# A change to a kernel

A Trainium2 kernel in raw Bass. Each change is traced through the code before it is run; then its result is given, and at the end why.

## The inputs

From the reference program:

~~~python
D_MODEL = 1024
BATCH = 1
SEQ = 1024
DEPTH = 1
CHUNK = 64
N_MIXERS = 3
N_HEADS = 16
HEAD_DIM = D_MODEL // N_HEADS
Q_BLOCK = 128
SG_CHUNK = 128
SG_WIDTH = D_MODEL
SG_GROUPS = 8
SG_GROUP_DIM = SG_WIDTH // SG_GROUPS
CONV_WIDTH = 31
D_FF = 4 * D_MODEL
N_A = (DEPTH + 2) // N_MIXERS
N_B = (DEPTH + 1) // N_MIXERS
N_C = DEPTH // N_MIXERS
EPS = 1e-6
D_MIX = D_MODEL
D_POOL = D_MIX // 4
POOL_WINDOWS = (2, 4, 8, 16)
N_POOL_GROUPS = len(POOL_WINDOWS)
POOL_GROUP = D_POOL // N_POOL_GROUPS
D_RWKV = D_MIX - D_POOL
HEAD_SIZE = 64
N_RWKV_HEADS = D_RWKV // HEAD_SIZE
D_DECAY_LORA = 64
D_AAA_LORA = 64
D_GATE_LORA = 128
D_RWKV_IN = 3 * D_RWKV + D_DECAY_LORA + D_AAA_LORA + D_GATE_LORA
D_IN = D_POOL + D_RWKV_IN
N_GROUPS = 4
EXPERTS_PER_GROUP = 8
N_EXPERTS = N_GROUPS * EXPERTS_PER_GROUP
TOP_K = 2
D_EXPERT = D_MODEL // 4
ROW_BLOCK = 128
LN_EPS = 1e-5
LNX_EPS = 64e-5
DEEPNORM_ALPHA = (2.0 * DEPTH) ** 0.25
DEEPNORM_BETA = (8.0 * DEPTH) ** -0.25
def setup_inputs(seed=0):
    out = dict(first_inputs(seed))
    for name, value in second_inputs(seed + 1).items():
        if name != "x":
            out[name + "_2"] = value
    return out
def setup_inputs(seed=0):
    import zlib
    import numpy as np
    out = dict(_drawn_inputs(seed))
    spreads = {}
    factors = {'norm_mix': 4.219,
     'fox_q_norm': 5.695,
     'fox_k_norm': 6.257,
     'a0_2': 4.622,
     'k_k_2': 23.644,
     'k_a_2': 3.193,
     'lnx_b_2': 28.92,
     'ln1_b_2': 3.768,
     'router_group_b_2': 4.998,
     'router_expert_b_2': 7.635,
     'ln2_b_2': 5.52,
     'w_up_2': 4.148,
     'lnx_g_2': 3.401}
    for name, (base, spread) in spreads.items():
        noise = np.random.default_rng([zlib.crc32(name.encode()), seed]).standard_normal(out[name].shape)
        drawn = base * np.exp(spread * noise) if base else spread * noise
        out[name] = __import__('jax').numpy.asarray(drawn.astype(out[name].dtype))
    for name, factor in factors.items():
        out[name] = (out[name] * factor).astype(out[name].dtype)
    return out
~~~

## The kernel

This version passes the check below. Parts that the changes do not touch are left out, as marked.

~~~python
from contextlib import ExitStack
import concourse.bass as bass
from concourse import mybir
F32 = mybir.dt.float32
BF16 = mybir.dt.bfloat16
I32 = mybir.dt.int32
U32 = mybir.dt.uint32
ALU = mybir.AluOpType
ACT = mybir.ActivationFunctionType
AX = mybir.AxisListType
P = 128
S = 1024
D = 1024
TT = S // P
# ... lines 15 to 18 left out
QKV = 3 * D
# ... lines 20 to 23 left out
    def __init__(self, nc, tag):
        self.nc, self.tag, self.stack = nc, tag, ExitStack()
# ... lines 26 to 30 left out
    def sb(self, name, shape, dt=F32):
        return self.stack.enter_context(self.nc.sbuf_tensor(f"{self.tag}_{name}", shape, dt))
    def ps(self, name, shape, dt=F32):
        return self.stack.enter_context(self.nc.psum_tensor(f"{self.tag}_{name}", shape, dt))
    def sem(self, name):
        handle = self.stack.enter_context(self.nc.semaphore(f"{self.tag}_{name}"))
        USED.append(handle)
        return handle
# ... lines 39 to 53 left out
    ident = scope.sb("ident", [P, P])
    ones = scope.sb("ones", [P, P])
    cumul = scope.sb("cumul", [P, P])
# ... lines 57 to 80 left out
        last = nc.tensor.matmul(pmod[:, m:m + 1], lhsT=acc[m // KT][:, (m % KT) * P:(m % KT + 1) * P],
                                rhs=ones[:, 0:1], start=True, stop=True)
# ... lines 83 to 100 left out
        acc = main[:, 0:2, 2 * D:3 * D]
        cols_in = s.sem("cols_in")
        x_in = [s.sem("x_in0"), s.sem("x_in1")]
# ... lines 104 to 209 left out
def stage_qkv(nc, hT, wf, fb, wf_in, w_qkv, qk_gain, main, sums, ss, f_rows, gates, norm, gain):
    CHUNKS = QKV // QN
# ... lines 212 to 223 left out
        ps = s.ps("ps", [P, 8, NB])
# ... lines 225 to 231 left out
        gain_in, mm, taken, part, squared, summed = (s.sem(n) for n in "gain_in mm taken part squared summed".split())
# ... lines 233 to 237 left out
        steps = [(c, i, name) for c in range(CHUNKS) for i in range(4) for name in order(i)]
# ... lines 239 to 362 left out
                def gather(c, i):
                    dve.wait_ge(taken, 4 * c + i + 1)
                    add(c, i, "c11", block_of(c, i, "c11"), "m2", first_copy)
                    add(c, i, "u2", u2, "m6", first_copy)
                    dve.wait_ge(part, part_at(c, i, "u2"))
                    if c < NORMED:
                        reduce_squares(c, i, "c11")
                    add(c, i, "u3", u3, "m7", u2)
                    add(c, i, "u4", u2, "m5", u2)
                    dve.wait_ge(part, part_at(c, i, "u3"))
                    add(c, i, "c22", block_of(c, i, "c22"), "m5", u3)
                    add(c, i, "c21", block_of(c, i, "c21"), "m4", u3)
                    if c < NORMED:
                        reduce_squares(c, i, "c22")
                        reduce_squares(c, i, "c21")
                    dve.wait_ge(part, part_at(c, i, "u4"))
                    add(c, i, "c12", block_of(c, i, "c12"), "m3", u2)
                    if c < NORMED:
                        reduce_squares(c, i, "c12")
                    dve.wait_ge(part, part_at(c, i, "c12"))
# ... lines 383 to 448 left out
    def __init__(self):
        self.at = {}
# ... lines 451 to 459 left out
        p, pos = g // TT, g % TT
# ... lines 461 to 476 left out
def stage_attention(nc, x, xres, qkv, norm, gain, tail, f_rows, w_ada, w_o, silu, ada_acc, ident, ident16, future16):
    first = attention_turns()
    with Scope(nc, "att") as s:
# ... lines 480 to 505 left out
        with nc.Block() as block:
# ... lines 507 to 530 left out
            def _(pe):
# ... lines 532 to 540 left out
                def scores(g):
# ... lines 542 to 544 left out
                    for c in range(parts_of(g)):
# ... lines 546 to 550 left out
                        for h in range(2):
                            hp = slice(h * HD, (h + 1) * HD)
                            ins = nc.tensor.matmul(score[:, 2 * (m % 2) + h, 0:n * P].rearrange("p (a b) -> p a b", b=P),
# ... lines 554 to 572 left out
                def with_v(g):
                    p, pos, i = g // TT, g % TT, tile_of(g)
# ... lines 575 to 596 left out
                for g in range(STEPS):
                    p, pos = g // TT, g % TT
# ... lines 599 to 614 left out
            def _(dve):
# ... lines 616 to 641 left out
                def out_rows(p, half):
# ... lines 643 to 661 left out
                for g in range(STEPS):
                    p, pos = g // TT, g % TT
# ... lines 664 to 682 left out
            def _(act):
# ... lines 684 to 702 left out
                def exps(g, h):
                    p, pos, i = g // TT, g % TT, tile_of(g)
# ... lines 705 to 713 left out
                for g in range(STEPS):
                    p, pos = g // TT, g % TT
# ... lines 716 to 752 left out
def finish_pass(nc, dve, C, gate, xres, t1, ended, base, copied):
    m1, m5, m6, m7, m2, m4, m3 = (C[:, i, :] for i in range(7))
    done = [0]
# ... lines 756 to 759 left out
    def row(c, t, n, from_step):
        cs = slice(n * NB, (n + 1) * NB)
        dve.wait_ge(ended, from_step)
        scaled = step(nc.vector.tensor_tensor(c, c, gate[:, cs], ALU.mult))
# ... lines 764 to 793 left out
def stage_out_mlp(nc, main, tail, early, w1, w2, w_head, xres, ada_acc, b_ada, cols, modc, gates, ones, ident):
# ... lines 795 to 799 left out
    with Scope(nc, "mlp") as s:
# ... lines 801 to 805 left out
        ps = s.ps("ps", [P, 8, NB])
# ... lines 807 to 823 left out
        mm, gated, added = s.sem("mm"), s.sem("gated"), s.sem("added")
        sq_done, var_ok, root, rstd_ok, xn_done, turned, h_taken = (
            s.sem(n) for n in "sq_done var_ok root rstd_ok xn_done turned h_taken".split())
        x_turned, x_taken, head_in = s.sem("x_turned"), s.sem("x_taken"), s.sem("head_in")
        w1_in = [s.sem(f"w1_in{n}") for n in range(2)]
        w2_in = [s.sem(f"w2_in{n}") for n in range(4)]
        up, down, taken, part, squared = s.sem("up"), s.sem("down"), s.sem("taken"), s.sem("part"), s.sem("squared")
# ... lines 831 to 854 left out
        def slot(j):
# ... lines 856 to 870 left out
        with nc.Block() as block:
# ... lines 872 to 912 left out
            def _(pe):
# ... lines 914 to 989 left out
                def down_product(g, j, name):
# ... lines 991 to 995 left out
                    T, S = down_sum[j % 2][0:3], down_sum[j % 2][3]
# ... lines 997 to 1118 left out
            def _(dve):
                def sums_of(n):
                    A11, A12, A21, A22 = (w1s[:, n % 2, k0:k0 + HK, f * P:(f + 1) * P]
                                          for f, k0 in ((0, 0), (0, HK), (1, 0), (1, HK)))
                    S = [sums[n % 2][:, i, :].rearrange("p (k f) -> p k f", k=HK) for i in range(4)]
# ... lines 1124 to 1156 left out
                def gather(n, j):
                    dve.wait_ge(taken, n + 1)
                    add(n, "u2", u2, "m6", first_copy)
                    dve.wait_ge(part, part_at(n, "u2"))
                    add(n, "u3", u3, "m7", u2)
                    add(n, "u4", u4, "m5", u2)
                    dve.wait_ge(part, part_at(n, "u3"))
                    add(n, "c22", c22, "m5", u3)
                    square(n, 2 * j + 1, QB, c22, "c22")
                    add(n, "c11", corner, "m2", first_copy)
                    square(n, 2 * j, 0, corner, "c11")
                    dve.wait_ge(squared, square_at(n, "c11"))
                    add(n, "c21", corner, "m4", u3)
                    square(n, 2 * j + 1, 0, corner, "c21")
                    dve.wait_ge(squared, square_at(n, "c21"))
                    add(n, "c12", corner, "m3", u4)
                    square(n, 2 * j, QB, corner, "c12")
                    dve.wait_ge(squared, square_at(n, "c12"))
                def down_sums(g, j, i, x):
                    at = FPAIRS * g + j
                    T, S = down_sum[j % 2][0:3], down_sum[j % 2][3]
# ... lines 1178 to 1291 left out
class Steps:
    def __init__(self, sem, names):
        self.sem, self.names = sem, names.split()
    def at(self, i, name):
        return i * len(self.names) + self.names.index(name) + 1
class Early:
    def __init__(self, scope, par_all):
        self.par_all = par_all
        self.ws = scope.sb("ws", [P, 3, KT, P])
        self.up = scope.sb("up", [P, 3, P])
        self.gains = scope.sb("gains", [P, PAIRS * P])
        self.cst = scope.sb("cst", [P, 4 + LEVELS + 1, WIN])
        self.head_of = scope.sb("head_of", [P, 2])
        self.keep = scope.sb("keep", [P, 2 * P])
def stage_pool(nc, main, tail, early, head_cols, pool_w, inv_count, lora_in, gate, xres, y_dram, ident, pre, A):
    PAD = 16
    LORA, POOLED = (3, 2), (1, 0)
    GROUP_ORDER = LORA + POOLED
    with Scope(nc, "pool") as s:
# ... lines 1311 to 1314 left out
        ps = s.ps("ps", [P, 8, NB])
        ws = early.rearrange("p (n k c) -> p n k c", n=4, k=KT)
# ... lines 1317 to 1319 left out
        acc = main[:, 6:8, 0:PAD + S]
# ... lines 1321 to 1323 left out
        mm, copied, cleared, ended = s.sem("mm"), s.sem("copied"), s.sem("cleared"), s.sem("ended")
        x_turned, x_taken, v, mapped, pooled, scaled, lora, bent = (
            s.sem(n) for n in "x_turned x_taken vector_step mapped pooled scaled lora bent".split())
        def place(half, n):
# ... lines 1328 to 1414 left out
                def done(ins):
                    step[0] += 1
                    ins.then_inc(v, 1)
                    dve.wait_ge(v, step[0])
# ... lines 1419 to 1460 left out
def stage_rwkv(nc, ps, main, tail, early, pre, w_rkv, lora_up, ln_rows, lora_in, w_mix, ident):
    UT = 2 * P
    UNITS = PAIRS * WPAIRS
    NW = UT // WIN
# ... lines 1465 to 1467 left out
    with Scope(nc, "rwkv") as s:
        ws, up, par_all, gains, cst, head_of, keep = pre.ws, pre.up, pre.par_all, pre.gains, pre.cst, pre.head_of, pre.keep
        xT, mixT = main[:, :, 2 * D:3 * D], main[:, :, 0:D]
# ... lines 1471 to 1533 left out
        def rows(e):
# ... lines 1535 to 1544 left out
        def each_unit(eng, body, around_last=None):
# ... lines 1546 to 1553 left out
        with nc.Block() as block:
# ... lines 1555 to 1917 left out
            def _(dve):
                tt, ts, stt = nc.vector.tensor_tensor, nc.vector.tensor_scalar, nc.vector.scalar_tensor_tensor
# ... lines 1920 to 1926 left out
                def body(q, col, new_pair, prev, win, nxt):
# ... lines 1928 to 1943 left out
                    def get(steps, unit, name, exists):
                        if exists:
                            wait(dve, steps, unit, name)
# ... lines 1947 to 2066 left out
def layer_norm_steps(nc, dve, src, stats, mv, g_row, b_row, n, done, root_ready, rooted):
# ... lines 2068 to 2072 left out
    done(nc.vector.reciprocal(mv[:, 2:3], mv[:, 2:3]))
# ... lines 2074 to 2076 left out
GROUPS = 4
PER_GROUP = 8
EXPERTS = GROUPS * PER_GROUP
D_EXP = D // 4
LOGITS = GROUPS + EXPERTS
MAX_MORE = S // P - 1
OVERFLOW = 2 * S // P - 1
BLOCKS = EXPERTS + OVERFLOW
# ... lines 2085 to 2106 stand in the diff
        ei = s.sb("ei", [P, 2, TT])
# ... lines 2108 to 2133 stand in the diff
                sp.dma_start(wr[:], w_router).then_inc(c_in, 16)
                sp.dma_start(br[:], b_router.partition_broadcast(P)).then_inc(c_in, 16)
                sp.dma_start(cnt[:], counts_in.partition_broadcast(P)).then_inc(c_in, 16)
                for n in range(AHEAD):
                    sp.dma_start(gu[n], w_gu[n]).then_inc(g_in, 16)
                    sp.dma_start(dn[n], w_d[n]).then_inc(g_in, 16)
                for t in range(TT):
                    sp.wait_ge(h_ready, t + 1)
                    sp.dma_start(h_dram[t * P:(t + 1) * P, :], hres[:, t, :]).then_inc(h_out, 16)
                sp.wait_ge(h_out, 16 * TT)
                sp.wait_ge(g_in, 32 * AHEAD)
            @block.tensor
            def _(pe):
# ... lines 2147 to 2151 left out
                def turn(t):
                    pe.wait_ge(h_ready, t + 1)
                    if t:
                        pe.wait_ge(taken, 2 * t)
# ... lines 2156 to 2159 left out
                def logits(t):
                    pe.wait_ge(taken, 2 * t + 2)
# ... lines 2162 to 2167 left out
                def count(t):
# ... lines 2169 to 2172 left out
                    last = nc.tensor.matmul(out, lhsT=cumul[:], rhs=both[:, t, :], start=True, stop=(t == 0))
                    if t:
                        last = nc.tensor.matmul(out, lhsT=ones[:], rhs=sums[:, t, :], start=False, stop=True)
                    if t == TT - 1:
# ... lines 2177 to 2182 stand in the diff
                        pe.wait_ge(mm_taken, t - 1)
                    mix(t, 0, range(KT))
                    mix(t, 1, range(0, 4))
                    turn(t - 1)
                    mix(t, 1, range(4, KT)).then_inc(mm, 1)
# ... lines 2188 to 2204 stand in the diff
                    act.wait_ge(turned, t + 1)
                    if t >= 2:
                        act.wait_ge(logit, t - 1)
                    for c in range(2):
                        nc.scalar.copy(hT[:, t % 2, 4 * c:4 * c + 4, :],
                                       ps[:, 4 + c, :].rearrange("p (k t) -> p k t", k=4)).then_inc(taken, 1)
# ... lines 2211 to 2216 left out
                act.wait_ge(exp_in, 2)
                nc.scalar.activation(gx[:], gx[:], ACT.Exp).then_inc(exps, 1)
                nc.scalar.activation(soft[:, 0, :], soft[:, 0, :], ACT.Exp).then_inc(exps, 1)
                act.wait_ge(exps, 2)
# ... lines 2221 to 2226 stand in the diff
                tt, ts, stt, red, ttr = (nc.vector.tensor_tensor, nc.vector.tensor_scalar, nc.vector.scalar_tensor_tensor,
                                         nc.vector.tensor_reduce, nc.vector.tensor_tensor_reduce)
                def done(ins):
                    step[0] += 1
                    ins.then_inc(v, 1)
                    dve.wait_ge(v, step[0])
                def normalise(t):
                    b = 2 * (t % 2)
                    h = hres[:, t, :]
                    dve.wait_ge(mm, t + 1)
# ... lines 2237 to 2240 left out
                    dve.sem_inc(h_ready, 1)
# ... lines 2242 to 2246 left out
                iota_g, iota_e, iota_p = cnt[:, IG:IG + GROUPS], cnt[:, IE:IE + EXPERTS], cnt[:, IOTA:IOTA + P]
                limits = cnt[:, IJ:IJ + MAX_MORE]
                def route(t):
# ... lines 2250 to 2252 left out
                    gl, el = lg[:, t, 0:GROUPS], lg[:, t, GROUPS:]
                    first_max(gl, iota_g, g4[:, 0, :], top[:, t, 0:1], top[:, t, 3:4], g4[:, 1, :])
                    done(ts(gx[:, t, :], gl, top[:, t, 0:1], None, ALU.subtract))
                    by_group = em[:].rearrange("p (g e) -> p g e", g=GROUPS)
                    done(tt(by_group, el.rearrange("p (g e) -> p g e", g=GROUPS),
                            g4[:, 1, :].unsqueeze(2).to_broadcast([P, GROUPS, PER_GROUP]), ALU.mult))
                    done(ts(g4[:, 2, :], g4[:, 1, :], -1.0, FAR, ALU.add, ALU.mult))
                    done(tt(by_group, by_group, g4[:, 2, :].unsqueeze(2).to_broadcast([P, GROUPS, PER_GROUP]), ALU.add))
                    first_max(em[:], iota_e, e32[:], top[:, t, 1:2], ei[:, 0, t:t + 1], oh[:, 0, t, :])
                    done(stt(out=em[:], in0=oh[:, 0, t, :], scalar=-3.0 * FAR, in1=em[:], op0=ALU.mult, op1=ALU.add))
# ... lines 2263 to 2281 stand in the diff
                done(nc.vector.memset(row[:, 2, :], 1.0))
                for t in range(TT):
                    normalise(t)
# ... lines 2285 to 2287 left out
                        route(t - 1)
                    if t >= 2:
                        find_slot(t - 2)
# ... lines 2291 to 2297 stand in the diff
                done(red(row[:, 1, :], more[:], AX.X, ALU.add))
# ... lines 2299 to 2307 stand in the diff
                done(tt(blk[:, 0], blk[:, 0], turns[:], ALU.add))
                done(tt(blk[:, 0], blk[:, 0], ei[:], ALU.subtract))
# ... lines 2310 to 2336 stand in the diff
        idx = s.sb("idx", [P, NW], I32)
        xT = s.sb("xT", [P, 2, KT, P])
        sil = s.sb("sil", [P, 2, D_EXP])
        hid = s.sb("hid", [P, 2, D_EXP])
        hT = s.sb("hT", [P, 2, 2, P])
        y = s.sb("y", [P, 2, D])
# ... lines 2343 to 2348 stand in the diff
        class Ring:
            pass
        pipe, more = Ring(), Ring()
        for ring, tag in ((pipe, "p"), (more, "o")):
# ... lines 2353 to 2359 stand in the diff
        r_in, g_in = s.sem("r_in"), [s.sem(f"g_in{n}") for n in range(RING)]
        weighed, scaled, summed, added, centre, squared, rooted, inverse, shifted, ready, stored = (s.sem(n) for n in (
# ... lines 2362 to 2367 stand in the diff
            def _(sp):
                def load(b, n):
                    sp.dma_start(gu[n], w_gu[b]).then_inc(w_in[n], 16)
                    sp.dma_start(dn[n], w_d[b]).then_inc(w_in[n], 16)
# ... lines 2372 to 2375 left out
                for n in range(2):
                    sp.dma_start(rows[:, n, :], ln_rows[n].partition_broadcast(P)).then_inc(r_in, 16)
                for n in range(2):
                    sp.sem_inc(w_in[n], 32)
                    sp.wait_ge(x_in[n], 16)
# ... lines 2381 to 2391 left out
                with sp.Fori(0, OVERFLOW) as b:
                    with sp.If(b < n_over):
                        e = sp.value_load(over[0:1, bass.ds(b, 1)], min_val=0, max_val=EXPERTS - 1)
                        sp.wait_ge(more.downed, b + 1)
                        sp.dma_start(gu[0], w_gu[e]).then_inc(o_w_in, 16)
                        sp.dma_start(dn[0], w_d[e]).then_inc(o_w_in, 16)
# ... lines 2398 to 2401 left out
                        sp.sem_inc(o_stored, 1)
                for t in range(TT):
                    sp.wait_ge(ready, t + 1)
                    sp.dma_start(out_rows[t * P:(t + 1) * P, :], hres[:, t, :]).then_inc(stored, 16)
                sp.wait_ge(stored, 16 * TT)
            @block.gpsimd
# ... lines 2408 to 2420 stand in the diff
                        pool.sem_inc(gate, 1)
                        gather(NW * j + n, n, bass.ds(NW * j + n, 1))
                pool.wait_ge(pipe.x_turned, EXPERTS)
                n_over = number_of_overflow(pool)
# ... lines 2425 to 2430 stand in the diff
                        pool.sem_inc(gate, 1)
                        nc.gpsimd.indirect_dma_start(out=xg[:, 0, :], out_offset=None, in_=h_dram,
                                                     in_offset=bass.IndirectOffsetOnAxis(ap=idx[:, 0:1], axis=0)
                                                     ).then_inc(o_x_in, 16)
                        pool.wait_ge(o_y_out, 16 * b + 16)
                        pool.sem_inc(gate, 1)
                for n in range(2):
                    pool.wait_ge(y_out[n], 16 * (EXPERTS // 2 + 1))
                pool.sem_inc(gate, 1)
                for t in range(TT):
                    if t >= RING:
                        pool.wait_ge(summed, t - RING + 1)
                    for c in range(2):
                        nc.gpsimd.indirect_dma_start(out=yg[:, t % RING, c, :], out_offset=None, in_=y_dram,
                                                     in_offset=bass.IndirectOffsetOnAxis(ap=dest[:, c, t:t + 1], axis=0)
                                                     ).then_inc(g_in[t % RING], 16)
            @block.tensor
            def _(pe):
# ... lines 2449 to 2468 left out
                def p_turn_x(b, n, turn):
                    pe.wait_ge(x_in[n], 16 * turn)
                    pe.wait_ge(pipe.x_taken, b + 1)
                    turn_x(pipe, b, n)
                def p_up(b, n, turn):
                    pe.wait_ge(w_in[n], 32 * turn)
                    pe.wait_ge(pipe.x_taken, b + 2)
# ... lines 2476 to 2495 left out
                pe.sem_inc(pipe.gated, 2)
                pe.sem_inc(pipe.h_turned, 2)
                pe.sem_inc(pipe.downed, 2)
                pe.sem_inc(more.downed, 1)
                pe.sem_inc(more.x_turned, 1)
# ... lines 2501 to 2510 left out
                for b in range(EXPERTS - NW, EXPERTS):
                    if b + 1 < EXPERTS:
                        p_up(b + 1, (b + 1) % NW, EXPERTS // NW)
                    p_turn_h(b, b % NW)
# ... lines 2515 to 2526 stand in the diff
                        up(more, b, 0)
                        pe.wait_ge(more.hidden, b + 1)
                        turn_h(more, b, 0)
                        pe.wait_ge(more.h_taken, b + 1)
                        down(more, b, 0)
                pe.wait_ge(weighed, 2 * TT)
                for t in range(TT):
                    weigh_rows(t)
            @block.scalar
            def _(act):
                def take_x(ring, b, n):
                    nc.scalar.copy(xT[:, n % 2, :, :].rearrange("p a b -> p (a b)"),
                                   px[:].rearrange("p a b -> p (a b)")).then_inc(ring.x_taken, 1)
# ... lines 2540 to 2555 left out
                act.sem_inc(pipe.x_taken, 1)
                act.sem_inc(pipe.y_taken_a, 1)
# ... lines 2558 to 2592 left out
            def _(dve):
# ... lines 2594 to 2613 left out
                def finish(t):
                    dve.wait_ge(rooted, t + 1)
                    nc.vector.reciprocal(mv[:, t, 3:4], mv[:, t, 3:4]).then_inc(inverse, 1)
                    dve.wait_ge(inverse, t + 1)
# ... lines 2618 to 2623 stand in the diff
                nc.vector.memset(eps[:], LN_EPS).then_inc(scaled, 1)
                for t in range(TT):
                    nc.vector.tensor_scalar(hres[:, t, :], hres[:, t, :], ALPHA, None, ALU.mult).then_inc(scaled, 1)
                dve.sem_inc(pipe.hidden, 2)
                dve.sem_inc(pipe.h_taken, 2)
                dve.sem_inc(pipe.y_taken_v, 1)
                dve.sem_inc(y_out[0], 16)
                dve.sem_inc(y_out[1], 16)
                dve.sem_inc(o_stored, 1)
# ... lines 2633 to 2638 left out
                        p_take_y(b, n, 2 * j + n // 2 + 1)
                for b in range(EXPERTS - NW, EXPERTS):
                    if b + 1 < EXPERTS:
# ... lines 2642 to 2647 stand in the diff
                    with dve.If(b < n_over):
                        dve.wait_ge(more.silu, b + 1)
                        hidden(more, b, 0)
# ... lines 2651 to 2657 left out
                for t in range(TT):
                    dve.wait_ge(summed, t + 1)
                    nc.vector.tensor_tensor_reduce(out=hres[:, t, :], in0=ps[:, 2 * (t % RING):2 * (t % RING) + 2, :].rearrange("p a b -> p (a b)"),
# ... lines 2661 to 2665 left out
                    if t >= 2:
                        dve.wait_ge(ready, t - 1)
# ... lines 2668 to 2672 left out
                dve.wait_ge(ready, TT)
def first_program(nc, A, scope, xres, f_rows, consts):
    ident, ones, cumul, ident16, future16 = consts
    main = scope.sb("main", [P, TT, QKV])
    gates = scope.sb("gates", [P, 2, D])
# ... lines 2678 to 2691 left out
    early = scope.sb("early", [P, 8 * NB])
    stage_out_mlp(nc, main, tail, early[:], A["w1"], A["w2"], A["w_head"], xres, ada_acc, A["b_ada"], cols, modc, gates, ones, ident)
    return main, tail, early[:], gates, norm[:]
def second_program(nc, A, scope, main, tail, early, gates, norm, xres, h_dram, y_dram, out_rows, consts):
    ident, ones, cumul = consts[:3]
    with Scope(nc, "mixing") as x:
        with Scope(nc, "pre") as p:
            pre = Early(p, norm.rearrange("p t h -> p (t h)")[:, 0:PAIRS * WPAIRS * NPAR])
            stage_pool(nc, main, tail, early, A["head_cols"], A["pool_w"], A["inv_count"], gates, gates[:, 1, :], xres, y_dram, ident, pre, A)
            ps = x.ps("ps", [P, 8, NB])
            stage_rwkv(nc, ps, main, tail, early, pre, A["w_rkv"], A["lora_up"], A["ln1"], gates, A["w_mix"], ident)
        dest = scope.sb("dest", [P, 2, TT], I32)
# ... lines 2704 to 2717 stand in the diff
    k, m = w.shape
    return w.reshape(k // P, P, m // n, n).transpose(2, 1, 0, 3)
def layouts_second(np, I):
# ... lines 2721 to 2724 left out
    head = np.concatenate([pool, rw[:, 3 * dr:]], axis=1)
# ... lines 2726 to 2757 left out
def layouts_third(np, I):
    gu = np.concatenate([I["exp_gate_2"][0], I["exp_up_2"][0]], axis=2)
    counts = np.concatenate([np.arange(GROUPS), np.arange(EXPERTS), np.arange(OVERFLOW), P * np.arange(1, MAX_MORE + 1),
# ... lines 2761 to 2785 left out
def kernel(**inputs):
# ... lines 2787 to 2789 left out
    I = {k: np.asarray(v) for k, v in inputs.items()}
    L = {**layouts_first(np, I), **layouts_second(np, I), **layouts_third(np, I)}
    nc = _bacc.Bacc("TRN2", target_bir_lowering=False, num_devices=1)
    arrays, A = {}, {}
    for name, a in L.items():
        a = np.ascontiguousarray(a)
        arrays[f"in_{name}"] = a
        A[name] = nc.dram_tensor(f"in_{name}", a.shape, mybir.dt.from_np(a.dtype), kind="ExternalInput").ap()
    out = nc.dram_tensor("out_0", (1, S, D), F32, kind="ExternalOutput").ap()
    h_rows = nc.dram_tensor("h_rows", (S, D), F32, kind="Internal").ap()
    f_rows = nc.dram_tensor("f_rows", (HEADS, S), F32, kind="Internal").ap()
    y_rows = nc.dram_tensor("y_rows", (ROWS, D), F32, kind="Internal").ap()
    USED.clear()
    with Scope(nc, "all") as g:
        consts = constants(nc, g)
        xres = g.sb("xres", [P, TT, D])
        main, tail, early, gates, norm = first_program(nc, A, g, xres, f_rows, consts)
# ... lines 2807 to 2810 left out
~~~

## The check

Each version is built for the chip and then run in the instruction-level simulator with its race detector on. The run must end, and the outputs must be finite and agree with the reference within bounds. A version can fail by a data race, a semaphore race, a deadlock, NaN or inf, wrong values, a read of memory that it has not written, or a refusal by the build. The simulator fills memory that was never written with NaN and refuses most reads of bytes that still belong to an earlier tile.

## Change 1, to the kernel above

~~~diff
--- before.py
+++ after.py
@@ -2085,22 +2085,34 @@
 ROWS = BLOCKS * P
 FAR = 1e30
 IOTA = GROUPS + EXPERTS + OVERFLOW + MAX_MORE
-def stage_mix_route(nc, ps, mixT, ws, rows, hres, h_dram, w_router, b_router, counts_in, dest, wgt, over, tok_of_row, w_gu, w_d, gu, dn,
+class Routing:
+    def __init__(self, scope):
+        self.cnt = scope.sb("cnt", [P, IOTA + P])
+        self.top = scope.sb("top", [P, TT, 4])
+        self.gx = scope.sb("gx", [P, TT, GROUPS])
+        self.soft = scope.sb("soft", [P, 4, TT])
+        self.tok = scope.sb("tok", [P, TT])
+        self.row = scope.sb("row", [P, 6, EXPERTS])
+        self.place = scope.sb("place", [P, 2, TT])
+        self.blk = scope.sb("blk", [P, 4, 2, TT])
+        self.in_more = scope.sb("in_more", [P, 2, TT, OVERFLOW])
+        self.ob = scope.sb("ob", [P, OVERFLOW + 1])
+        self.x_in = [scope.sem(f"x_in{n}") for n in range(4)]
+def stage_mix_route(nc, ps, mixT, ws, rows, hres, h_dram, w_router, b_router, counts_in, dest, tok_of_row, routing, xg, w_gu, w_d, gu, dn,
                     ones, cumul, ident):
     IG, IE, IB, IJ = 0, GROUPS, GROUPS + EXPERTS, GROUPS + EXPERTS + OVERFLOW
     AHEAD = 2
+    cnt, top, gx, soft, tok = routing.cnt, routing.top, routing.gx, routing.soft, routing.tok
+    row, place, blk, x_in = routing.row, routing.place, routing.blk, routing.x_in
     with Scope(nc, "mixr") as s:
         stats = s.sb("stats", [P, 2, 6])
         mv = s.sb("mv", [P, 3])
         hT = s.sb("hT", [P, 2, KT, P])
         wr = s.sb("wr", [P, KT, LOGITS])
         br = s.sb("br", [P, LOGITS])
-        cnt = s.sb("cnt", [P, IOTA + P])
         lg = s.sb("lg", [P, TT, LOGITS])
-        top = s.sb("top", [P, TT, 4])
         own = s.sb("own", [P, TT])
         g4 = s.sb("g4", [P, 3, GROUPS])
-        gx = s.sb("gx", [P, TT, GROUPS])
         em = s.sb("em", [P, EXPERTS])
         e32 = s.sb("e32", [P, EXPERTS])
         oh = s.sb("oh", [P, 2, TT, EXPERTS])
@@ -2108,26 +2120,23 @@
         both = s.sb("both", [P, TT, EXPERTS])
         sums = s.sb("sums", [P, TT + 1, EXPERTS])
         pos = s.sb("pos", [P, 2, TT])
-        past = s.sb("past", [P, 2, MAX_MORE])
+        past = s.sb("past", [P, 2, TT, MAX_MORE])
         turns = s.sb("turns", [P, 2, TT])
-        place = s.sb("place", [P, 2, TT])
-        slot = s.sb("slot", [P, 2, TT, P])
+        slot = s.sb("slot", [P, 2, 2, P])
+        toh = s.sb("toh", [P, 2, TT, EXPERTS])
         base = s.sb("base", [P, 2 * TT, EXPERTS])
-        blk = s.sb("blk", [P, 4, 2, TT])
-        in_blk = s.sb("in_blk", [P, 2 * TT, BLOCKS])
-        row = s.sb("row", [P, 6, EXPERTS])
         more = s.sb("more", [P, EXPERTS, MAX_MORE])
-        ble = s.sb("ble", [P, OVERFLOW, EXPERTS])
-        ob = s.sb("ob", [P, OVERFLOW + 1])
-        soft = s.sb("soft", [P, 4, TT])
         toki = s.sb("toki", [P, TT], I32)
-        tok = s.sb("tok", [P, TT])
         c_in, g_in = s.sem("c_in"), s.sem("g_in")
         mm, mm_taken, v, root_ready, rooted, h_ready, h_out = (s.sem(n) for n in
                                                                "mm mm_taken vector_step root_ready rooted h_ready h_out".split())
         turned, taken, logit, lg_taken, both_ready, counted, pos_taken, total = (
             s.sem(n) for n in "turned taken logit lg_taken both_ready counted pos_taken total".split())
-        exp_in, exps, blocked, found, ready, tok_ready = (s.sem(n) for n in "exp_in exps blocked found ready tok_ready".split())
+        exp_in, exps, slotted, found, ready, tok_ready = (s.sem(n) for n in "exp_in exps slotted found ready tok_ready".split())
+        rows_known, slotted_half = s.sem("rows_known"), s.sem("slotted_half")
+        acc = s.sb("acc", [P, EXPERTS])
+        def rows_at(t):
+            return ps[:, 4, 0:EXPERTS] if t >= TT - 2 else ps[:, 7, (TT + 1) * EXPERTS:(TT + 2) * EXPERTS]
         with nc.Block() as block:
             @block.sync
             def _(sp):
@@ -2177,6 +2186,14 @@
                         last = nc.tensor.matmul(ps[:, 7, TT * EXPERTS:(TT + 1) * EXPERTS], lhsT=ones[:], rhs=sums[:, TT, :],
                                                 start=True, stop=True)
                     last.then_inc(counted, 1)
+                def first_rows(t):
+                    pe.wait_ge(slotted, t + 1)
+                    if t >= TT - 2:
+                        pe.wait_ge(taken, 2 * TT)
+                    for c in range(2):
+                        last = nc.tensor.matmul(rows_at(t), lhsT=slot[:, c, t % 2, :], rhs=toh[:, c, t, :],
+                                                start=(c == 0 and t != TT - 1), stop=(c == 1 and t != TT - 2))
+                    last.then_inc(found, 1)
                 pe.sem_inc(mm, 1)
                 for t in range(1, TT):
                     if t >= 2:
@@ -2188,17 +2205,17 @@
                     if t == 1:
                         pe.wait_ge(c_in, 48)
                     logits(t - 1)
+                    if t >= 3:
+                        first_rows(t - 3)
                     if t >= 2:
                         count(t - 2)
                 turn(TT - 1)
                 logits(TT - 1)
+                first_rows(TT - 3)
                 count(TT - 2)
                 count(TT - 1)
-                pe.wait_ge(blocked, 1)
-                for n in range(2 * TT):
-                    last = nc.tensor.matmul(ps[:, 6, 0:BLOCKS], lhsT=slot[:, n // TT, n % TT, :], rhs=in_blk[:, n, :],
-                                            start=(n == 0), stop=(n == 2 * TT - 1))
-                last.then_inc(found, 1)
+                first_rows(TT - 2)
+                first_rows(TT - 1)
             @block.scalar
             def _(act):
                 def take(t):
@@ -2221,6 +2238,13 @@
             @block.gpsimd
             def _(pool):
                 nc.gpsimd.iota(toki[:], pattern=[[P, TT]], base=0, channel_multiplier=1).then_inc(tok_ready, 1)
+                pool.wait_ge(mm, TT)
+                pool.wait_ge(h_out, 16 * TT)
+                pool.wait_ge(rows_known, 1)
+                for n in range(len(x_in)):
+                    nc.gpsimd.indirect_dma_start(out=xg[:, n, :], out_offset=None, in_=h_dram,
+                                                 in_offset=bass.IndirectOffsetOnAxis(ap=tok_of_row[:, n:n + 1], axis=0)
+                                                 ).then_inc(x_in[n], 16)
             @block.vector
             def _(dve):
                 step = [0]
@@ -2263,19 +2287,26 @@
                     first_max(em[:], iota_e, e32[:], top[:, t, 2:3], ei[:, 1, t:t + 1], oh[:, 1, t, :])
                     done(tt(both[:, t, :], oh[:, 0, t, :], oh[:, 1, t, :], ALU.add))
                     tt(sums[:, t + 1, :], sums[:, t, :], both[:, t, :], ALU.add).then_inc(both_ready, 1)
+                    done(tt(toh[:, :, t, :], oh[:, :, t, :], tok[:, t:t + 1].unsqueeze(2).to_broadcast([P, 2, EXPERTS]), ALU.mult))
                 def find_slot(t):
                     dve.wait_ge(both_ready, TT if t == TT - 1 else t + 1)
                     dve.wait_ge(counted, t + 1)
+                    if 0 < t < TT - 1:
+                        dve.wait_ge(found, t)
+                        if t == 1:
+                            done(nc.vector.tensor_copy(acc[:], rows_at(t - 1)))
+                        else:
+                            done(tt(acc[:], acc[:], rows_at(t - 1), ALU.add))
                     for c in range(2):
                         ttr(out=e32[:], in0=oh[:, c, t, :], in1=ps[:, 7, t * EXPERTS:(t + 1) * EXPERTS], scale=1.0, scalar=-1.0,
                             op0=ALU.mult, op1=ALU.add, accum_out=pos[:, c, t:t + 1]).then_inc(pos_taken, 1)
                         dve.wait_ge(pos_taken, 2 * t + c + 1)
-                    done(tt(past[:], pos[:, :, t:t + 1].to_broadcast([P, 2, MAX_MORE]),
-                            limits.unsqueeze(1).to_broadcast([P, 2, MAX_MORE]), ALU.is_ge))
-                    done(red(turns[:, :, t], past[:], AX.X, ALU.add))
-                    done(stt(out=place[:, :, t], in0=turns[:, :, t], scalar=-float(P), in1=pos[:, :, t], op0=ALU.mult, op1=ALU.add))
+                    if t >= 2:
+                        dve.wait_ge(found, t - 1)
                     for c in range(2):
-                        done(ts(slot[:, c, t, :], iota_p, place[:, c, t:t + 1], tok[:, t:t + 1], ALU.is_equal, ALU.mult))
+                        ts(slot[:, c, t % 2, :], iota_p, pos[:, c, t:t + 1], None, ALU.is_equal).then_inc(slotted_half, 1)
+                    dve.wait_ge(slotted_half, 2 * t + 2)
+                    dve.sem_inc(slotted, 1)
                 dve.wait_ge(tok_ready, 1)
                 done(nc.vector.tensor_copy(tok[:], toki[:]))
                 done(nc.vector.memset(sums[:, 0, :], 0.0))
@@ -2291,7 +2322,10 @@
                 route(TT - 1)
                 tt(soft[:, 0, :], top[:, :, 2], top[:, :, 1], ALU.subtract).then_inc(exp_in, 2)
                 find_slot(TT - 2)
-                dve.wait_ge(counted, TT)
+                find_slot(TT - 1)
+                dve.wait_ge(found, TT)
+                done(tt(acc[:], acc[:], rows_at(TT - 1), ALU.add))
+                nc.vector.tensor_copy(tok_of_row[:, 0:EXPERTS], acc[:]).then_inc(rows_known, 1)
                 done(nc.vector.tensor_copy(row[:, 0, :], ps[:, 7, TT * EXPERTS:(TT + 1) * EXPERTS]))
                 done(tt(more[:], row[:, 0, :].unsqueeze(2).to_broadcast([P, EXPERTS, MAX_MORE]),
                         limits.unsqueeze(1).to_broadcast([P, EXPERTS, MAX_MORE]), ALU.is_gt))
@@ -2299,9 +2333,12 @@
                 done(nc.vector.tensor_tensor_scan(row[:, 3, :], row[:, 2, :], row[:, 1, :], 0.0, ALU.mult, ALU.add))
                 done(tt(row[:, 4, :], row[:, 3, :], row[:, 1, :], ALU.subtract))
                 done(ts(row[:, 5, :], row[:, 4, :], float(EXPERTS - 1), None, ALU.add))
-                find_slot(TT - 1)
                 def flat(a):
                     return a.rearrange("p c t -> p (c t)")
+                done(tt(past[:].rearrange("p c t m -> p (c t) m"), flat(pos[:]).unsqueeze(2).to_broadcast([P, 2 * TT, MAX_MORE]),
+                        limits.unsqueeze(1).to_broadcast([P, 2 * TT, MAX_MORE]), ALU.is_ge))
+                done(red(flat(turns[:]), past[:].rearrange("p c t m -> p (c t) m"), AX.X, ALU.add))
+                done(stt(out=place[:], in0=turns[:], scalar=-float(P), in1=pos[:], op0=ALU.mult, op1=ALU.add))
                 done(tt(base[:], oh[:].rearrange("p c t e -> p (c t) e"), row[:, 5, :].unsqueeze(1).to_broadcast([P, 2 * TT, EXPERTS]),
                         ALU.mult))
                 done(red(flat(blk[:, 0]), base[:], AX.X, ALU.add))
@@ -2310,27 +2347,13 @@
                 done(ts(blk[:, 1], turns[:], 0.5, None, ALU.is_gt))
                 done(tt(blk[:, 0], blk[:, 0], blk[:, 1], ALU.mult))
                 done(tt(blk[:, 2], blk[:, 0], ei[:], ALU.add))
-                tt(in_blk[:], flat(blk[:, 2]).unsqueeze(2).to_broadcast([P, 2 * TT, BLOCKS]),
-                   iota_p[:, 0:BLOCKS].unsqueeze(1).to_broadcast([P, 2 * TT, BLOCKS]), ALU.is_equal).then_inc(blocked, 1)
                 done(stt(out=blk[:, 3], in0=blk[:, 2], scalar=float(P), in1=place[:], op0=ALU.mult, op1=ALU.add))
                 nc.vector.tensor_copy(dest[:], blk[:, 3]).then_inc(ready, 1)
-                done(tt(ble[:], row[:, 3, :].unsqueeze(1).to_broadcast([P, OVERFLOW, EXPERTS]),
-                        cnt[:, IB:IB + OVERFLOW].unsqueeze(2).to_broadcast([P, OVERFLOW, EXPERTS]), ALU.is_le))
-                done(red(ob[:, 0:OVERFLOW], ble[:], AX.X, ALU.add))
-                done(ts(ob[:, 0:OVERFLOW], ob[:, 0:OVERFLOW], float(EXPERTS - 1), None, ALU.min))
-                done(nc.vector.tensor_copy(ob[:, OVERFLOW:], row[:, 3, EXPERTS - 1:]))
-                nc.vector.tensor_copy(over[:], ob[0:1, :]).then_inc(ready, 1)
+                dve.wait_ge(ready, 1)
+                dve.wait_ge(rows_known, 1)
                 dve.wait_ge(exps, 2)
-                done(red(soft[:, 1, :], gx[:], AX.X, ALU.add))
-                done(ts(soft[:, 2, :], soft[:, 0, :], 1.0, None, ALU.add))
-                done(tt(soft[:, 1, :], soft[:, 1, :], soft[:, 2, :], ALU.mult))
-                done(nc.vector.reciprocal(wgt[:, 0, :], soft[:, 1, :]))
-                tt(wgt[:, 1, :], wgt[:, 0, :], soft[:, 0, :], ALU.mult).then_inc(ready, 1)
-                dve.wait_ge(found, 1)
-                nc.vector.tensor_copy(tok_of_row[:], ps[:, 6, 0:BLOCKS]).then_inc(ready, 1)
-                dve.wait_ge(ready, 4)
-def stage_experts_combine(nc, h_dram, w_gu, w_d, gu, dn, xg, over, tok_of_row, y_dram, room, rows, diag, hres, dest, wgt, ln_rows, out_rows,
-                          ident):
+def stage_experts_combine(nc, h_dram, w_gu, w_d, gu, dn, xg, over, tok_of_row, routing, y_dram, room, rows, diag, hres, dest, wgt, ln_rows,
+                          out_rows, ident):
     NW = 4
     RING = 4
     with Scope(nc, "ex") as s:
@@ -2343,6 +2366,9 @@
         yg = room.rearrange("p (r c) d -> p r c d", c=2)
         mv = s.sb("mv", [P, TT, 4])
         eps = s.sb("eps", [P, 1])
+        place_of = s.sb("place_of", [P, 2 * TT, P])
+        ble = s.sb("ble", [P, OVERFLOW, EXPERTS])
+        cnt, row, blk, soft, gx, in_more, ob = (routing.cnt, routing.row, routing.blk, routing.soft, routing.gx, routing.in_more, routing.ob)
         ps = s.ps("ps", [P, 2 * RING, NB])
         px, pg, ph, py = (ps[:, 2 * n:2 * n + 2, :] for n in range(4))
         names = "x_turned x_taken gated silu hidden h_turned h_taken downed y_taken_a y_taken_v"
@@ -2353,7 +2379,9 @@
             (ring.x_turned, ring.x_taken, ring.gated, ring.silu, ring.hidden, ring.h_turned, ring.h_taken, ring.downed,
              ring.y_taken_a, ring.y_taken_v) = (s.sem(f"{tag}_{n}") for n in names.split())
         w_in = [s.sem(f"w_in{n}") for n in range(NW)]
-        x_in = [s.sem(f"x_in{n}") for n in range(NW)]
+        x_in = routing.x_in
+        placed, listed, o_found, o_rows, late, over_known = (s.sem(n) for n in (
+            "placed listed o_found o_rows late over_known".split()))
         y_out = [s.sem("y_out0"), s.sem("y_out1")]
         idx_ready, gate = s.sem("idx_ready"), s.sem("pool_gate")
         o_w_in, o_x_in, o_y_out, o_idx, o_stored = (s.sem(n) for n in "o_w_in o_x_in o_y_out o_idx o_stored".split())
@@ -2362,6 +2390,7 @@
             "weighed scaled summed added centre squared rooted inverse shifted ready stored".split()))
         y_rows = y_dram.rearrange("(b p) d -> b p d", p=P)
         def number_of_overflow(eng):
+            eng.wait_ge(over_known, 1)
             return eng.value_load(over[0:1, OVERFLOW:OVERFLOW + 1], min_val=0, max_val=OVERFLOW)
         with nc.Block() as block:
             @block.sync
@@ -2408,13 +2437,14 @@
             def _(pool):
                 def gather(b, n, index):
                     nc.gpsimd.tensor_copy(idx[:, n:n + 1], tok_of_row[:, index]).then_inc(idx_ready, 1)
-                    pool.wait_ge(idx_ready, b + 1)
+                    pool.wait_ge(idx_ready, b - NW + 1)
                     pool.sem_inc(gate, 1)
                     nc.gpsimd.indirect_dma_start(out=xg[:, n, :], out_offset=None, in_=h_dram,
                                                  in_offset=bass.IndirectOffsetOnAxis(ap=idx[:, n:n + 1], axis=0)
                                                  ).then_inc(x_in[n], 16)
-                for n in range(NW):
-                    gather(n, n, slice(n, n + 1))
+                for n in range(2 * TT):
+                    nc.gpsimd.tensor_scalar(place_of[:, n, :], cnt[:, IOTA:IOTA + P], routing.place[:, n // TT, n % TT:n % TT + 1], None,
+                                            ALU.is_equal).then_inc(placed, 1)
                 with pool.Fori(1, EXPERTS // NW) as j:
                     for n in range(NW):
                         pool.wait_ge(pipe.x_turned, NW * j + n - NW + 1)
@@ -2425,6 +2455,7 @@
                 with pool.Fori(0, OVERFLOW) as b:
                     with pool.If(b < n_over):
                         pool.wait_ge(more.x_turned, b + 1)
+                        pool.wait_ge(o_rows, 1)
                         pool.sem_inc(gate, 1)
                         nc.gpsimd.tensor_copy(idx[:, 0:1], tok_of_row[:, bass.ds(b + EXPERTS, 1)]).then_inc(o_idx, 1)
                         pool.wait_ge(o_idx, b + 1)
@@ -2515,12 +2546,20 @@
                     if b + 2 < EXPERTS:
                         p_turn_x(b + 2, (b + 2) % NW, EXPERTS // NW)
                     p_down(b, b % NW)
+                pe.wait_ge(pipe.x_taken, EXPERTS + 1)
+                pe.wait_ge(placed, 2 * TT)
+                pe.wait_ge(listed, 1)
+                for n in range(2 * TT):
+                    last = nc.tensor.matmul(px[:, 0, 0:OVERFLOW], lhsT=place_of[:, n, :], rhs=in_more[:, n // TT, n % TT, :],
+                                            start=(n == 0), stop=(n == 2 * TT - 1))
+                last.then_inc(o_found, 1)
                 pe.wait_ge(pipe.y_taken_a, EXPERTS + 1)
                 pe.wait_ge(pipe.y_taken_v, EXPERTS + 1)
                 n_over = number_of_overflow(pe)
                 with pe.Fori(0, OVERFLOW) as b:
                     with pe.If(b < n_over):
                         pe.wait_ge(o_x_in, 16 * b + 16)
+                        pe.wait_ge(o_rows, 1)
                         turn_x(more, b, 0)
                         pe.wait_ge(o_w_in, 32 * b + 32)
                         pe.wait_ge(more.x_taken, b + 1)
@@ -2618,6 +2657,31 @@
                     dve.wait_ge(shifted, t + 1)
                     nc.vector.scalar_tensor_tensor(out=hres[:, t, :], in0=y[:, t % 2, :], scalar=mv[:, t, 3:4], in1=rows[:, 1, :],
                                                    op0=ALU.mult, op1=ALU.add).then_inc(ready, 1)
+                steps = [0]
+                def done(ins):
+                    steps[0] += 1
+                    ins.then_inc(late, 1)
+                    dve.wait_ge(late, steps[0])
+                tt, ts, red = nc.vector.tensor_tensor, nc.vector.tensor_scalar, nc.vector.tensor_reduce
+                done(tt(ble[:], row[:, 3, :].unsqueeze(1).to_broadcast([P, OVERFLOW, EXPERTS]),
+                        cnt[:, GROUPS + EXPERTS:GROUPS + EXPERTS + OVERFLOW].unsqueeze(2).to_broadcast([P, OVERFLOW, EXPERTS]), ALU.is_le))
+                done(red(ob[:, 0:OVERFLOW], ble[:], AX.X, ALU.add))
+                done(ts(ob[:, 0:OVERFLOW], ob[:, 0:OVERFLOW], float(EXPERTS - 1), None, ALU.min))
+                done(nc.vector.tensor_copy(ob[:, OVERFLOW:], row[:, 3, EXPERTS - 1:]))
+                nc.vector.tensor_copy(over[:], ob[0:1, :]).then_inc(over_known, 1)
+                in_all = in_more[:].rearrange("p c t b -> p (c t) b")
+                done(tt(in_all, blk[:, 2].rearrange("p c t -> p (c t)").unsqueeze(2).to_broadcast([P, 2 * TT, OVERFLOW]),
+                        cnt[:, IOTA + EXPERTS:IOTA + BLOCKS].unsqueeze(1).to_broadcast([P, 2 * TT, OVERFLOW]), ALU.is_equal))
+                for c in range(2):
+                    last = tt(in_more[:, c], in_more[:, c], routing.tok[:].unsqueeze(2).to_broadcast([P, TT, OVERFLOW]), ALU.mult)
+                    if c == 0:
+                        done(last)
+                last.then_inc(listed, 1)
+                done(red(soft[:, 1, :], gx[:], AX.X, ALU.add))
+                done(ts(soft[:, 2, :], soft[:, 0, :], 1.0, None, ALU.add))
+                done(tt(soft[:, 1, :], soft[:, 1, :], soft[:, 2, :], ALU.mult))
+                done(nc.vector.reciprocal(wgt[:, 0, :], soft[:, 1, :]))
+                done(tt(wgt[:, 1, :], wgt[:, 0, :], soft[:, 0, :], ALU.mult))
                 for t in range(TT):
                     for c in range(2):
                         nc.vector.tensor_scalar(diag[:, c, t, :], ident[:], wgt[:, c, t:t + 1], None, ALU.mult).then_inc(weighed, 1)
@@ -2642,6 +2706,8 @@
                         p_hidden(b + 1, b + 1)
                     p_take_h(b, b)
                     p_take_y(b, b, b // 2 + 1)
+                dve.wait_ge(o_found, 1)
+                nc.vector.tensor_copy(tok_of_row[:, EXPERTS:BLOCKS], px[:, 0, 0:OVERFLOW]).then_inc(o_rows, 1)
                 dve.wait_ge(y_out[0], 16 * (EXPERTS // 2 + 1))
                 n_over = number_of_overflow(dve)
                 with dve.Fori(0, OVERFLOW) as b:
@@ -2704,14 +2770,15 @@
         wgt = scope.sb("wgt", [P, 2, TT])
         over = scope.sb("over", [1, OVERFLOW + 1], I32)
         tok_of_row = scope.sb("tok_of_row", [P, BLOCKS], I32)
+        routing = Routing(scope)
         own = early.rearrange("p (n f d) -> p n f d", n=2, f=2)
         gu = [main[:, :, c:c + NB] for c in (2 * D, 2 * D + NB, D, D + NB)]
         dn = [own[:, 0], own[:, 1], main[:, 0:2, 0:D], main[:, 2:4, 0:D]]
-        stage_mix_route(nc, ps, main[:, :, 0:D], main[:, :, D:2 * D], gates, xres, h_dram, A["w_router"], A["b_router"], A["counts"], dest, wgt,
-                        over, tok_of_row, A["w_gu"], A["w_d"], gu, dn, ones, cumul, ident)
+        stage_mix_route(nc, ps, main[:, :, 0:D], main[:, :, D:2 * D], gates, xres, h_dram, A["w_router"], A["b_router"], A["counts"], dest,
+                        tok_of_row, routing, main[:, 4:8, 0:D], A["w_gu"], A["w_d"], gu, dn, ones, cumul, ident)
     diag = tail[:, 0:2 * D].rearrange("p (c t n) -> p c t n", c=2, t=TT)
-    stage_experts_combine(nc, h_dram, A["w_gu"], A["w_d"], gu, dn, main[:, 4:8, 0:D], over, tok_of_row, y_dram, main[:, :, 2 * D:3 * D],
-                          gates, diag, xres, dest, wgt, A["ln2"], out_rows, ident)
+    stage_experts_combine(nc, h_dram, A["w_gu"], A["w_d"], gu, dn, main[:, 4:8, 0:D], over, tok_of_row, routing, y_dram,
+                          main[:, :, 2 * D:3 * D], gates, diag, xres, dest, wgt, A["ln2"], out_rows, ident)
 def col(v):
     return v.reshape(-1, P).T
 def chunks(w, n):
~~~

### Trace

**Step 1. Hunks in order.**
- `Routing` moves `cnt, top, gx, soft, tok, row, place, blk` to the outer scope. It adds `in_more [P,2,8,15]` and also moves `ob` and the four `x_in` semaphores.
- `mixr` buffers: `slot` shrinks to two parities, and `toh`, `acc` and a wider `past` appear. `in_blk` goes, and `ble` moves to the expert stage. New semaphores are `slotted`, `slotted_half` and `rows_known`.
- PE: `first_rows(t)` writes `rows_at(t)`. That is bank 7 columns 288..319 for t=0..5 and bank 4 columns 0..31 for t=6,7.
- Pool: four indirect gathers into `xg = main[:,4:8,0:D]` move into the routing stage.
- DVE: `toh`, the `acc` sums and a one-hot `slot`. `past`, `turns` and `place` are computed once, at the end.
- Expert stage: `place_of` on Pool, `ble`, `over`, `in_more` and `wgt` on DVE, a 16-matmul product into `px` bank 0, and a copy to `tok_of_row[:,32:47]`. New semaphores are `placed, listed, o_found, o_rows, late, over_known`.
- The callers pass `routing` and `xg`.

**Step 2. Does the PE/DVE handshake cycle?** In PE trip T the order is `logits(T-1)`, `first_rows(T-3)`, `count(T-2)`. DVE trip T runs `find_slot(T-2)`, which waits `counted >= T-1` and, for 0<t<7, `found >= T-2`.
- T=3: `first_rows(0)` waits `slotted >= 1`, given by `find_slot(0)` in DVE trip 2. It gives found=1, then `count(1)` gives counted=2. `find_slot(1)` needs exactly these.
- T=7: `first_rows(4)` needs slotted 5, from `find_slot(4)` in trip 6.
- Tail: `first_rows(5)` needs slotted 6, from `find_slot(5)` in trip 7. Then come `count(6)` and `count(7)`. `find_slot(6)` needs counted 7 and found 6. `find_slot(7)` needs both_ready 8, counted 8 and found 6. `first_rows(6)` and `first_rows(7)` follow, giving found=8.

There is no cycle.

**Step 3. Does a half of `slot` get overwritten early?** `find_slot(t)` writes parity t%2, last read by `first_rows(t-2)`. The line `dve.wait_ge(found, t - 1)` for t>=2 is met only when t-1 groups have finished, `first_rows(t-2)` included. t=7 waits for 6, which is `first_rows(5)`. Closed. Both halves are complete before `sem_inc(slotted)`, because of `wait_ge(slotted_half, 2 * t + 2)`.

**Step 4. Bank 7 collisions.** `first_rows(t)` starts after slotted t+1, so the `ttr` reads of `find_slot(t)` have ended (`pos_taken` is waited). The `acc` read in `find_slot(t)` follows both counted t+1 and found t. The next PE writer in the loop is `first_rows(t)`, which waits for slotted t+1. In the tail `count(7)` follows `count(6)` at once, while `find_slot(6)` reads bank 7. The waits of `count` (lines 2169 to 2172) are left out. DVE increments `pos_taken`, and `find_slot(6)` makes its `acc` read before its `pos_taken` increments, so a wait there on those increments would cover the new read too. This stays unseen.

**Step 5. Accumulation flags.** In bank 7 each `first_rows` pair is start then stop with no other matmul between them. The cleared bits of other columns matter to no open group, because each `count` also issues its pair adjacently. In bank 4, t=6 has start on c=0 and no stop. t=7 has start=False and stop on c=1. No other start touches bank 4 between them: all turns are earlier on PE, and `pe.wait_ge(taken, 2 * TT)` ends the ACT reads. The Trainium skill's PSUM page says a matmul without the first flag adds where the bit is set, so the four products sum.

**Step 6. Is the list complete?** `acc` copies rows 0 at t=1, then adds rows 1..5 at t=2..6. After `found >= 8` it adds `rows_at(7)`, which holds 6 and 7 together. All eight tiles count once. `slot` is 1 where pos equals the column index, so pos>=128 drops out. `toh` carries the token number, and its `done` precedes `slotted`. Shapes [P,128] by [P,32] give [128,32]. Good.

**Step 7. Early gathers.** `xg` lies over `mixT`. Mm is 1 plus seven increments, so `mm >= 8` means the last `mix` ended. `h_out >= 128` means all eight stores landed. `rows_known` orders `tok_of_row[:,0:32]`. The prefetches use columns from 2D upward and `early`, both disjoint from `xg`. The `x_in` semaphores outlive the block, and PE waits 16 there in the next stage. These gathers have no `sem_inc(gate)` before them. The combine gathers at t>=RING also follow a bare wait, so the gate is not needed for order as printed. The rest of `Scope` (lines 26 to 30) is left out, so how outer semaphores are cleared is unseen.

**Step 8. Counts in the Pool loop.** The first loop trip has b=4 and waits `idx_ready >= b-NW+1 = 1`, which is the first copy. The last has b=31 and waits 28. `x_in[n]` still gets eight increments of 16. Consistent.

**Step 9. Late routing.** `turns`, `place` and `blk[:,2]` use completed `pos`. An overflow block index is row5 + turns, at least 32, and is compared with `cnt[:, IOTA+32:IOTA+47]`, 15 columns. `in_more` is then multiplied by `tok`, and `listed` follows the c=1 half. c=0 is waited through `late`. `exps` was waited in the earlier block, so `soft[:,0]` and `gx` hold exponentials. Every `over` load through `number_of_overflow` now has `wait_ge(over_known, 1)`, and DVE raises it before its main loop.

**Step 10. Bank 0 in the expert stage.** x_taken is 1 plus 32, so `x_taken >= 33` means ACT has read every `px`. `placed >= 16` and `listed >= 1` come early from Pool and DVE. The sixteen matmuls form one group, and DVE copies after `o_found`. Inside the overflow loop `pe.wait_ge(o_rows, 1)` guards `turn_x`.

With n_over = 0 the guarded body never runs. PE then passes `y_taken_a/v >= 33` and `weighed >= 16` and reaches `weigh_rows(0)`, whose output the combine code reads from `ps[:, 0:2]`. `y_taken_v` comes before the DVE copy, and Pool's `y_out` waits do not include it. So no printed line orders that copy before the write. `weigh_rows` is left out, and so is whatever its wait involves. With n_over >= 1, o_rows closes it. The mean load is 2·1024/32 = 64 of 128 rows, and the router biases are scaled by 5 and 7.6 while `ln1_b_2` also shifts the logits. Some expert above 128 rows looks likely but is not certain.

**Step 11. Operands and space.** Pool's `place_of` reads SBUF only. PSUM is read by DVE with one PSUM input each time. `mixr` loses 6144 bytes in `slot` and 3008 in `in_blk`, and gains 2048 in `toh`. The expert stage grows by 8192 + 1920 bytes, plus about 3.3 KB of Routing. The whole total is not formable, since `tail` and others are unprinted.

**Step 12. Weighing.** The list construction, counts and accumulation all close. What remains is the bank 0 copy if no expert overflows, then space and unseen semaphore clearing. The riskiest new access is DVE's read of `px[:, 0, 0:OVERFLOW]`, closed by `pe.wait_ge(o_rows, 1)` when at least one overflow block runs. The forecast is a pass, with a data race as the main alternative.

Verdict before the run: it passes the check (chance of passing: 72 in 100).

### Result

The version failed with a data race.

~~~text
PsumBankConflict: PSUM bank conflict (core 0): PE WRITE(ex_ps) and the earlier DVE READ(ex_ps) both use PSUM bank 0, partitions 0-31, and nothing orders them: the earlier instruction is DVE instruction #4170 and engine PE is only synchronized with DVE instructions through #4169.
Prior Instruction I-28192 : DVE TensorCopy wait:S[ex_o_found]>=1 out=[dt.int32@all_tok_of_row_set+32:[[47, 128], [1, 15]]] in=[dt.float32@ex_ps_set:[[4096, 128], [1, 15]]]  update:S[ex_o_rows]++1
Current Instruction I-27810 :  PE Matmult wait:S[ex_g_in0]>=32 out=[dt.float32@ex_ps_set:[[4096, 128], [1, 512]]] in=[dt.float32@all_main_set+2048:[[24576, 128], [1, 512]], dt.float32@all_tail_set:[[3584, 128], [1, 128]]] start_tensor_calc=True stop_tensor_calc=False tile_size=(128, 128) tile_position=(0, 0) 
~~~

## Why change 1 failed

Another version passed the same check. Against the failing version:

~~~diff
--- before.py
+++ after.py
@@ -2569,6 +2569,7 @@
                         pe.wait_ge(more.h_taken, b + 1)
                         down(more, b, 0)
                 pe.wait_ge(weighed, 2 * TT)
+                pe.wait_ge(o_rows, 1)
                 for t in range(TT):
                     weigh_rows(t)
             @block.scalar
~~~

After the expert loop DVE runs `nc.vector.tensor_copy(tok_of_row[:, EXPERTS:BLOCKS], px[:, 0, 0:OVERFLOW]).then_inc(o_rows, 1)`, which is I-28192, a read of PSUM bank 0. The one PE wait on `o_rows` stands inside `with pe.If(b < n_over):`. When no overflow block runs (likely here, not printed by the message), PE goes from the `y_taken_v` wait to `pe.wait_ge(weighed, 2 * TT)`. DVE raises `weighed` before its expert loop, so this covers nothing later. The first combine product, I-27810, then writes 512 columns of bank 0. Its `g_in` wait comes from Pool gathers, which wait for `y_out` and not for the copy. PE is therefore ordered only through DVE #4169, likely the last increment of `y_taken_v`; the copy is #4170.

The added `pe.wait_ge(o_rows, 1)` before `weigh_rows` cures this on both branches.

The rule comes from the message and from the Trainium skill's PSUM page: a TensorE write and a VectorE access in one bank and quadrant at once raise `PSUM_COLLISION`, and a colliding read mostly returns wrong data. A chip is exposed too, though the time for the last stores and gathers makes an actual overlap improbable (not run). The list would be unused with zero overflow, but an actual overlap would still raise the error status.

The trace in hindsight. Step 10 reached the fault and did not follow it. It wrote that "no printed line orders that copy before the write" for n_over = 0, then set this aside because "Some expert above 128 rows looks likely". That rested on a guess about router skew, against its own mean of 64 rows out of 128. An ordering must hold for every value of `n_over`, and zero is allowed by `min_val=0`. The printed places settle it: `o_rows` is waited by PE only under `pe.If(b < n_over)`, and the increments of `weighed` precede the DVE loop.

Step 12 repeated the error by naming the conditional wait as the closing line and forecasting a pass. Step 7 closed the missing `sem_inc(gate)` by pointing to the combine gathers, which stand in the version that passed; that and the later pass show only that the check does not object to a bare wait there. The counts in steps 2, 8 and 11 stand on recount.

To carry over. When a new PSUM read is released by a semaphore that the next writer of that bank waits on only inside a runtime `If`, trace the path on which the body never runs and look for a wait there that covers the read.
